# A change to a kernel

A Trainium2 kernel in raw Bass. Each change is traced through the code before it is run; then its result is given, and at the end why.

## The inputs

From the reference program:

~~~python
D_MODEL = 1024
BATCH = 1
SEQ = 512
DEPTH = 2
DEC_BATCH = 8
DEC_SEQ = 1
PAST_LEN = 1024
PAGE_SIZE = 128
N_MIXERS = 2
N_CONV_LAYERS = (DEPTH + 1) // 2
N_ATTN_LAYERS = DEPTH // 2
SC_WIDTH = 3
GROUPS = ((128, 1), (512, 4), (2048, 16))
N_GROUPS = len(GROUPS)
H_SLOT = 8
HEAD_DIM = 64
ATTN_WIDTH = H_SLOT * HEAD_DIM
QKV_WIDTH = N_GROUPS * 3 * ATTN_WIDTH
N_BUCKETS = 32
MAX_DISTANCE = 2048
QB = 128
D_FF = 2816
FFN_CONV_WIDTH = 3
EPS = 1e-6
SCALE = HEAD_DIM ** -0.5
NEG = -1e30
kernel_name = 'hybrid_shortconv_dilated_swa_convffn_step'
_drawn_inputs = setup_inputs
def setup_inputs(seed: int = 0) -> dict:
    key = jax.random.key(seed)
    ks = jax.random.split(key, 24)
    def nrm(k, shape, scale):
        return scale * jax.random.normal(k, shape, jnp.float32)
    buf = [min(win, PAST_LEN) for win, _ in GROUPS]
    return {
        'x_prompt': nrm(ks[0], (BATCH, SEQ, D_MODEL), 1.0),
        'x_sample': nrm(ks[1], (DEC_BATCH, DEC_SEQ, D_MODEL), 1.0),
        'state_sc_conv': nrm(ks[2], (N_CONV_LAYERS, DEC_BATCH, SC_WIDTH - 1, D_MODEL), 1.0),
        'cache_kv_d1': nrm(ks[3], (N_ATTN_LAYERS, DEC_BATCH, buf[0], 2, H_SLOT, HEAD_DIM), 1.0),
        'cache_kv_d4': nrm(ks[4], (N_ATTN_LAYERS, DEC_BATCH, buf[1], 2, H_SLOT, HEAD_DIM), 1.0),
        'cache_kv_d16': nrm(ks[5], (N_ATTN_LAYERS, DEC_BATCH, buf[2], 2, H_SLOT, HEAD_DIM), 1.0),
        'state_ffn_conv': nrm(ks[6], (DEPTH, DEC_BATCH, FFN_CONV_WIDTH - 1, D_FF), 1.0),
        'norm_mix': 1.0 + nrm(ks[7], (DEPTH, D_MODEL), 0.02),
        'norm_ffn': 1.0 + nrm(ks[8], (DEPTH, D_MODEL), 0.02),
        'sc_w_in': nrm(ks[9], (N_CONV_LAYERS, D_MODEL, 3 * D_MODEL), D_MODEL ** -0.5),
        'sc_conv_w': nrm(ks[10], (N_CONV_LAYERS, SC_WIDTH, D_MODEL), SC_WIDTH ** -0.5),
        'sc_w_out': nrm(ks[11], (N_CONV_LAYERS, D_MODEL, D_MODEL), D_MODEL ** -0.5),
        'attn_w_qkv': nrm(ks[12], (N_ATTN_LAYERS, D_MODEL, QKV_WIDTH), D_MODEL ** -0.5),
        'attn_q_norm': 1.0 + nrm(ks[13], (N_ATTN_LAYERS, HEAD_DIM), 0.02),
        'attn_k_norm': 1.0 + nrm(ks[14], (N_ATTN_LAYERS, HEAD_DIM), 0.02),
        'attn_w_out': nrm(ks[15], (N_ATTN_LAYERS, ATTN_WIDTH, D_MODEL), ATTN_WIDTH ** -0.5),
        'rel_bias': nrm(ks[16], (N_BUCKETS, N_GROUPS * H_SLOT), 0.5),
        'ffn_w_gate': nrm(ks[17], (DEPTH, D_MODEL, D_FF), D_MODEL ** -0.5),
        'ffn_w_up': nrm(ks[18], (DEPTH, D_MODEL, D_FF), D_MODEL ** -0.5),
        'ffn_conv_w': nrm(ks[19], (DEPTH, FFN_CONV_WIDTH, D_FF), FFN_CONV_WIDTH ** -0.5),
        'ffn_conv_b': nrm(ks[20], (DEPTH, D_FF), 0.02),
        'ffn_w_down': nrm(ks[21], (DEPTH, D_FF, D_MODEL), D_FF ** -0.5),
    }
def setup_inputs(seed=0):
    import zlib
    import numpy as np
    out = dict(_drawn_inputs(seed))
    spreads = {}
    factors = {'attn_q_norm': 8.0, 'attn_k_norm': 4.128, 'ffn_conv_b': 5.049}
    for name, (base, spread) in spreads.items():
        noise = np.random.default_rng([zlib.crc32(name.encode()), seed]).standard_normal(out[name].shape)
        drawn = base * np.exp(spread * noise) if base else spread * noise
        out[name] = __import__('jax').numpy.asarray(drawn.astype(out[name].dtype))
    for name, factor in factors.items():
        out[name] = (out[name] * factor).astype(out[name].dtype)
    return out
~~~

## The kernel

This version passes the check below. Parts that the changes do not touch are left out, as marked.

~~~python
import math
from contextlib import ExitStack
import numpy as np
import concourse.bass as bass
from concourse import mybir
F32 = mybir.dt.float32
F32R = mybir.dt.float32r
ALU = mybir.AluOpType
ACT = mybir.ActivationFunctionType
AX_X = mybir.AxisListType.X
P = 128
D = 1024
# ... lines 13 to 15 left out
HALF = 260
# ... lines 17 to 21 left out
DH = 64
AW = H * DH
# ... lines 24 to 37 left out
SCALE = DH ** -0.5
# ... lines 39 to 91 left out
        self.eng, self.sem, self.base = eng, sem, 0
        self.it, self.per, self.local = 0, 0, 0
    def begin(self, it=0, per=0):
        self.it, self.per, self.local = it, per, 0
# ... lines 96 to 102 left out
def build(nc, x_prompt, x_sample, state_sc, cache1, cache4, cache16, state_ffn, norm_mix, norm_ffn, sc_w_in,
# ... lines 104 to 112 left out
    with ExitStack() as ctx:
        def sb(name, shape, dt=F32):
            return ctx.enter_context(nc.sbuf_tensor(name, shape, dt))
        def sem(name):
            return ctx.enter_context(nc.semaphore(name))
# ... lines 118 to 130 left out
        sq = sv[:, 0:2 * HALF].rearrange("p (h n) -> p h n", h=2)
# ... lines 132 to 137 left out
        newh_tok = sb("newh_tok", [P, 4 * P])
        ident = sb("ident", [P, P])
        rms_ones = sb("rms_ones", [P, P])
        head_ones = sb("head_ones", [P, P])
        gq = sb("gq", [P, 2])
        small = sb("small", [P, 8])
        ACTB = 2 * FK * 2 * HALF
        with ExitStack() as same:
            yh_r = same.enter_context(nc.sbuf_tensor("yh", [P, FK, 2, HALF], F32R))[:]
            yl_r = same.enter_context(nc.sbuf_tensor("yl", [P, FK, 2, HALF], F32R))[:]
        big = sb("big", [P, ACTB])
        yh = yh_r.bitcast(F32)
        NYT = NP_
        pos = [NYT * 2 * HALF]
        def attn(cols):
            o = pos[0]
            if o < FK * 2 * HALF < o + cols:
                o = (FK + NYT) * 2 * HALF
            pos[0] = o + cols
            assert pos[0] <= ACTB, pos[0]
            return big[:, o:o + cols]
        TT = SEQ + NS
        qka = attn(2 * 6 * SEQ).rearrange("p (u t n) -> p u t n", u=2, t=6)
        qk_t = attn(2 * TT).rearrange("p (t n) -> p t n", t=2)
        inv = attn(2 * TT).rearrange("p (t n) -> p t n", t=2)
        v_t = attn(2 * SEQ).rearrange("p (t n) -> p t n", t=2)
        pos[0] = (FK + NYT) * 2 * HALF
        kv_tok = attn(2 * NG * 4 * 2 * P).rearrange("p (u g t k d) -> p u g t k d", u=2, g=NG, t=4, k=2)
        tb = attn(2 * TBW).rearrange("p (j n) -> p j n", j=2)
        lg = attn(6 * P)
        pr = attn(6 * P)
        o32 = t1
        skv = sb("skv", [P, 3, NS, P])
        samp = sb("samp", [P, 3 * NG, NS])
        row_q = sb("row_q", [NG * NS, P])
        row_kv = sb("row_kv", [2 * NG * NS, P])
        rb = sb("rb", [NB + 1, NG * H])
        acc = ctx.enter_context(nc.psum_tensor("acc", [P, 2, 2, 512], F32))
        M = ctx.enter_context(nc.psum_tensor("M", [P, 2, 512], F32))
        N = ctx.enter_context(nc.psum_tensor("N", [P, 2, 512], F32))
        chunk_loaded = [sem(f"chunk_loaded{s}") for s in range(4)]
        hi_done = sem("hi_done")
        split_done = sem("split_done")
        chunk_used = sem("chunk_used")
        acc_free = sem("acc_free")
        dve_chain = sem("dve_chain")
        act_chain = sem("act_chain")
        x_in = [sem(f"x_in{i}") for i in range(2)]
        xs_arrived = sem("xs_arrived")
        gain_rows_in = sem("gain_rows_in")
        rows_in = sem("rows_in")
        gains_in = sem("gains_in")
        rb_in = sem("rb_in")
        pool_set = sem("pool_set")
        setup_t = sem("setup_t")
        params_ready = sem("params_ready")
        gain_ready = sem("gain_ready")
        xt_ready = sem("xt_ready")
        x_ready = sem("x_ready")
        h_ready = sem("h_ready")
        sq_ready = sem("sq_ready")
        hl_ready = sem("hl_ready")
        ssq_ready = sem("ssq_ready")
        ms_ready = sem("ms_ready")
        r_ready = sem("r_ready")
        u_ready = sem("u_ready")
        c0_ready = sem("c0_ready")
        rows_kept = sem("rows_kept")
        conv_done = sem("conv_done")
        silu_ready = sem("silu_ready")
        y_ready = sem("y_ready")
        yh_ready = sem("yh_ready")
        yl_ready = sem("yl_ready")
        rows_t = sem("rows_t")
        rows_tok = sem("rows_tok")
        vec_mm = sem("vec_mm")
        vec_sb = sem("vec_sb")
        vec_out = sem("vec_out")
        tab_out = sem("tab_out")
        tb_in = sem("tb_in")
        qk_ready = sem("qk_ready")
        qsq_ready = sem("qsq_ready")
        qms_ready = sem("qms_ready")
        inv_ready = sem("inv_ready")
        norm_ready = sem("norm_ready")
        s_ready = sem("s_ready")
        softmax_steps = sem("softmax_steps")
        neg_ready = sem("neg_ready")
        e_ready = sem("e_ready")
        p_ready = sem("p_ready")
        pt_ready = sem("pt_ready")
        pt_act = sem("pt_act")
        pt_dve = sem("pt_dve")
        o_ready = sem("o_ready")
        o_kept = sem("o_kept")
        kt_ready = sem("kt_ready")
        vt_ready = sem("vt_ready")
        kt_kept = sem("kt_kept")
        vt_kept = sem("vt_kept")
        kv_out = sem("kv_out")
        rowq_t = sem("rowq_t")
        rowq_kept = sem("rowq_kept")
        rowq_out = sem("rowq_out")
        row_t = sem("row_t")
        row_kept = sem("row_kept")
        row_out = sem("row_out")
        hots_in = sem("hots_in")
        samp_rb = sem("samp_rb")
        skv_in = [sem(f"skv_in{i}") for i in range(3)]
        last_q_in = [sem(f"last_q_in{i}") for i in range(2)]
        last_k_in = sem("last_k_in")
        last_v_in = sem("last_v_in")
        samp_prod = sem("samp_prod")
        samp_lt = sem("samp_lt")
        samp_l = sem("samp_l")
        samp_m = sem("samp_m")
        samp_e = sem("samp_e")
        samp_p = sem("samp_p")
        samp_pt = sem("samp_pt")
        samp_pts = sem("samp_pts")
        samp_v = sem("samp_v")
        ys_hi = sem("ys_hi")
        ys_lo = sem("ys_lo")
        wo3_in = sem("wo3_in")
        wo3_hi = sem("wo3_hi")
        wo3_lo = sem("wo3_lo")
        wo_used = sem("wo_used")
        fin_t = sem("fin_t")
        fin_s = sem("fin_s")
        fin_xs = sem("fin_xs")
        out_done = sem("out_done")
        copied = sem("copied")
        stages, at = [], (0, 0, [0] * 4)
        for per_body, iters, tiles in ((12, 2, 12), (4, 2, 4), (4, FK // 2, 4), (12, 2, 4),
                                       (9 * NP_, 1, 9 * NP_), (8, 1, 8), (4, FK // 2, 4), (12, 2, 4)):
            stages.append(Stage(*at, per_body, iters, tiles))
            at = stages[-1].end()
        S_IN, S_OUT, S_GU0, S_DN0, S_QKV, S_WO, S_GU1, S_DN1 = stages
        DN_CUT = ((0, 8), (8, 15), (15, 22))
        def split_tiles(st, it, c):
            if (st is S_WO and it == 0) or (st is S_QKV and it == 1):
                return NP_ - 1
            return DK
        def kmajor(w):
            return w.rearrange("(k p) n -> p k n", p=P)
        SLOT = NS * P
        def free_slot(i):
            o = 6 * P + i * SLOT
            return held[:, o:o + SLOT].rearrange("p (b d) -> p b d", b=NS)
        def skey(ps, g):
            return free_slot(0) if ps == NP_ - 1 and g == 2 else skv[:, (0, 2, 0)[g]]
        def squery(ps, g):
            return free_slot(g) if ps == NP_ - 1 and g else skv[:, 1]
        def sval(ps, g):
            return skv[:, (1, 2, 0)[g]] if ps < NP_ - 1 else free_slot(NG + g)
        PT = (lg[:, 0:4 * P], lg[:, 4 * P:6 * P])
        PT_LAST = (held[:, 0:4 * P], held[:, 4 * P:6 * P])
        W = 2 * NS
        sl, lt = u[0:W, 2:2 + NSC], u[:, 2 + NSC:2 + NSC + NG * W].rearrange("p (g m) -> p g m", g=NG)
        se, pts = cv[0:W, 0:NSC], cv[:, NSC:NSC + NG * W].rearrange("p (g m) -> p g m", g=NG)
        hots = y32[0:NB].rearrange("p h n -> p (h n)")[:, 0:NSC + 2]
        rbs = newh[0:NB, 0:NG * NP_ * W].rearrange("p (g q b h) -> p g q b h", g=NG, q=NP_, b=NS)
        def logit_parts(bank):
            return (bank[0:W, 0, HALF:HALF + P], bank[0:W, 1, HALF:HALF + P], bank[0:W, 1, HALF + P:HALF + P + SK[2]])
        wo_h = yh_r[:, NYT:NYT + 2].rearrange("p f h n -> p (f h n)")[:, 0:DK * P].rearrange("p (m n) -> p m n", m=DK)
        wo_l = yl_r[:, NYT:NYT + 2].rearrange("p f h n -> p (f h n)")[:, 0:DK * P].rearrange("p (m n) -> p m n", m=DK)
# ... lines 304 to 315 left out
        def _(sp):
# ... lines 317 to 343 left out
            for i in range(2):
                sp.dma_start(gq[i * DH:(i + 1) * DH, 0:1], q_norm.rearrange("o d -> d o")).then_inc(gains_in, 16)
                sp.dma_start(gq[i * DH:(i + 1) * DH, 1:2], k_norm.rearrange("o d -> d o")).then_inc(gains_in, 16)
# ... lines 347 to 383 left out
            def weights(cc):
# ... lines 385 to 387 left out
                elif cc < 9 * NP_ + DK:
# ... lines 389 to 402 left out
            def pair_rows_out(p):
                sp.wait_ge(vt_kept, 3 * p + 3)
                sp.wait_ge(kt_kept, 3 * p + 3)
                cols = slice(p * P, (p + 1) * P)
# ... lines 407 to 420 left out
            def sample_loads(ps, c):
# ... lines 422 to 429 left out
                elif c == 1:
# ... lines 431 to 433 left out
                elif c == 2:
# ... lines 435 to 440 left out
                elif c == 3:
# ... lines 442 to 445 left out
                elif c == 4:
# ... lines 447 to 497 left out
        def _(pool):
            pool.memset(ident[:], 0.0).then_inc(pool_set, 1)
            pool.memset(rms_ones[:], 1.0 / D).then_inc(pool_set, 1)
            pool.memset(head_ones[:], 0.0).then_inc(pool_set, 1)
# ... lines 502 to 504 left out
            for i in range(2):
                pool.wait_ge(pool_set, 4 + i)
                s = slice(i * DH, i * DH + DH)
                pool.memset(head_ones[s, s], 1.0 / DH).then_inc(pool_set, 1)
# ... lines 509 to 512 left out
            with pool.Fori(0, NS) as b:
                n = 0
                for g, rows, pieces, desc in plan:
                    for i in range(pieces):
                        pool.wait_ge(chunk_used, b * 24 + (8 + 5 * n))
                        n += 1
                        lo = i * rows * row
                        pool.dma_start(
                            flat_out[g][bass.ds(b, 1), lo:lo + rows * row].rearrange("o (a c) -> (o a) c", a=desc),
                            flat_in[g][bass.ds(b, 1), lo + row:lo + row + rows * row]
# ... lines 523 to 544 left out
        UNITS = [(hh_, c) for hh_ in range(2) for c in range(NCLS)]
# ... lines 546 to 548 left out
        def _(act):
# ... lines 550 to 568 left out
            def gained(norm, m, n):
# ... lines 570 to 577 left out
                nc.scalar.activation(sq, x[:, bass.ds(m, 1)].rearrange("p o h n -> p (o h) n"),
# ... lines 579 to 653 left out
            def rows_out(layer):
# ... lines 655 to 658 left out
                for j in range(4):
                    lo, hi = j * nt, (j + 1) * nt
                    if lo < ns:
                        n = min(hi, ns) - lo
                        act.dma_start(srows[lo:lo + n, :], newh_tok[0:n, j * P:(j + 1) * P]).then_inc(out_done, 16)
                    if hi > ns:
                        a = max(lo, ns)
                        act.dma_start(prows[a - ns:hi - ns, :], newh_tok[a - lo:nt, j * P:(j + 1) * P]) \
# ... lines 667 to 687 left out
            def pt_copy(n, pt=PT):
                act.wait_ge(pt_ready, n + 1)
                nc.scalar.activation(pt[0], N[:, 0, :], ACT.Copy).then_inc(pt_act, 1)
            def head_rms(q):
# ... lines 692 to 695 left out
                ch.after(nc.scalar.activation(t, N[:, :, 0:HALF], ACT.Ln, bias=small[:, 7:8]))
                nc.scalar.activation(t, t, ACT.Exp, scale=-0.5).then_inc(inv_ready, 1)
            def keep_v(p, g):
# ... lines 699 to 701 left out
                nc.scalar.activation(kv_tok[:, p % 2, g, :, 1, :], N[:, 0, :].rearrange("p (t d) -> p t d", t=4),
# ... lines 703 to 722 left out
            def sample_y(ps, bank):
                act.wait_ge(samp_v, ps + 1)
                for h2 in range(2):
                    s = slice(h2 * DH, h2 * DH + DH)
                    last = nc.scalar.activation(yh_r[s, ps, :, HP:HALF],
                                                bank[s, 1, HALF + h2:HALF + W:2].rearrange("p (h n) -> p h n", h=2),
                                                ACT.Copy)
                last.then_inc(ys_hi, 1)
            for cc in range(9 * NP_):
# ... lines 732 to 749 left out
                elif c:
                    head_rms(p * 6 + 2 * (c // 3) + c % 3 - 1)
                step(S_QKV, 0, cc)
                if c % 3 < 2:
                    q = p * 6 + 2 * (c // 3) + c % 3
                    act.wait_ge(qk_ready, q + 1)
                    nc.scalar.activation(sq, qk_t[:, q % 2, :].rearrange("p (h n) -> p h n", h=2),
# ... lines 757 to 788 left out
        def _(dve):
# ... lines 790 to 801 left out
            def gained(norm, m, n, last=False):
# ... lines 803 to 810 left out
                V.tensor_tensor(ssq[:], ssq[:], sq, ALU.add).then_inc(ssq_ready, 1)
            def rms(norm):
                dve.wait_ge(ms_ready, 2 * norm + 1)
                V.tensor_scalar(r[:], N[:, :, 0:HALF], EPS, None, ALU.add).then_inc(ms_ready, 1)
# ... lines 815 to 841 left out
            V.tensor_copy(params[:, 0:7 * DK], N[:, 1, 0:7 * DK]).then_inc(params_ready, 1)
            V.tensor_copy(x[:, :, :, HP:HALF],
                          N[:, 1, 64:64 + DK * NS].rearrange("p (m h n) -> p m h n", m=DK, h=2))
# ... lines 845 to 854 left out
            for v in range(DK):
                it, j = v // 4, v % 4
                for c, dst in enumerate((bb[:], cc_[:], xx)):
# ... lines 858 to 863 left out
                    if v == 0 and c == 1:
                        dve.wait_ge(setup_t, 2)
                        V.tensor_copy(params[:, 7 * DK:NPC], N[:, 0, 0:8 * FK])
                        V.tensor_copy(hist_sc[:].rearrange("p x f -> p (x f)"), N[:, 0, 8 * FK:8 * FK + P])
                        V.tensor_copy(hist_ffn[:, 0].rearrange("p x f -> p (x f)"), N[:, 1, 0:16 * FK]) \
# ... lines 869 to 880 left out
                if v == 0:
                    dve.wait_ge(setup_t, 3)
                    V.tensor_copy(hist_ffn[:, 1].rearrange("p x f -> p (x f)"), N[:, 1, 0:16 * FK]) \
# ... lines 884 to 887 left out
            def rows_flush(n):
                dve.wait_ge(rows_t, n + 1)
                if n == 0:
                    V.tensor_copy(newh_tok[:, 0:P], N[:, 1, 0:P])
                    V.tensor_copy(newh_tok[0:16, P:2 * P], N[0:16, 1, P:2 * P]).then_inc(rows_tok, 1)
                else:
                    dve.wait_ge(out_done, 16 * (2 if n == 1 else 7 + 2 * NG))
                    nt = 18 * FK // 4
                    V.tensor_copy(newh_tok[0:nt, :], N[0:nt, 1, :]).then_inc(rows_tok, 1)
            for m in range(DK):
# ... lines 898 to 901 left out
                if m == 1:
# ... lines 903 to 905 left out
                    V.tensor_copy(vec_sb_t[:, 1024:1536], N[0:H, 0, :]).then_inc(vec_sb, 1)
# ... lines 907 to 955 left out
            def unit_pt(n, pt=PT):
                dve.wait_ge(pt_ready, n + 1)
                V.tensor_copy(pt[1], N[:, 1, 0:256]).then_inc(pt_dve, 1)
            def unit_o(n, bank=M):
                h2, cls = UNITS[n % 8]
                dve.wait_ge(o_ready, n + 1)
                s = slice(h2 * DH, h2 * DH + DH)
                dst = o32[s].rearrange("p h n -> p (h n)")[:, 0:SEQ].rearrange("p (i c) -> p i c", c=NCLS)[:, :, cls]
                V.tensor_copy(dst, bank[s, 1, 2 * P:3 * P]).then_inc(o_kept, 1)
            def unit_softmax(n, between=None):
                h2, cls = UNITS[n % 8]
# ... lines 967 to 969 left out
                ch.after(V.tensor_tensor_reduce(out=lg[:, 0:512], in0=M[:, 0, :], in1=tb[:, h2, b0:b0 + SEQ],
# ... lines 971 to 973 left out
                V.tensor_tensor_reduce(out=lg[:, 512:768], in0=M[:, 1, 0:256], in1=tb[:, h2, T0W:TBW],
# ... lines 975 to 1028 left out
            def keep_k(p, g):
# ... lines 1030 to 1032 left out
                V.tensor_copy(kv_tok[:, p % 2, g, :, 0, :], N[:, 1, :].rearrange("p (t d) -> p t d", t=4))                     .then_inc(kt_kept, 1)
# ... lines 1034 to 1053 left out
            def sample_max(ps, bank):
                dve.wait_ge(samp_l, ps + 1)
                for g, part in enumerate(logit_parts(bank)):
# ... lines 1057 to 1068 left out
            def sample_y(ps, bank):
                dve.wait_ge(ys_hi, ps + 1)
                for h2 in range(2):
                    s = slice(h2 * DH, h2 * DH + DH)
                    last = V.tensor_tensor(yl_r[s, ps, :, HP:HALF],
                                           bank[s, 1, HALF + h2:HALF + W:2].rearrange("p (h n) -> p h n", h=2),
# ... lines 1075 to 1122 left out
            for n in range(8):
                def between(n=n):
                    if n:
                        unit_o(n0 + n - 1, N)
# ... lines 1127 to 1146 left out
            unit_o(n0 + 7, N)
            pair_y(p)
            sample_y(p, acc[:, 1])
            def last_residual(m):
# ... lines 1151 to 1153 left out
                V.tensor_tensor(x[:, m], (M, N)[m % 2][:, :, 0:HALF], x[:, m], ALU.add).then_inc(x_ready, 1)
# ... lines 1155 to 1166 left out
            for t in range(4):
                dve.wait_ge(fin_t, t + 1)
                V.tensor_copy(ytok[:, t, :].rearrange("p (h n) -> p h n", h=2), (M, N)[t % 2][:]) \
# ... lines 1170 to 1173 left out
        def _(pe):
            T = nc.tensor
            def transpose(out, in_):
                k = in_.shape[0]
                return T.transpose(out, in_, ident[0:k, 0:k])
            def products(st, it, c, par, nk, xh, xl, k0, first, last, inserts=None, free_d=2):
                g = st.chunk(it, c)
                pe.wait_ge(split_done, g + 5)
                for k in range(nk):
                    if inserts and k in inserts:
                        inserts[k]()
                    for n, (w, a) in enumerate(((wh, xh), (wh, xl), (wl, xh))):
                        for h2 in range(2):
                            ins = T.matmul(acc[:, par, h2, 0:HALF], w[c % 2][:, k, :], a[:, k0 + k, h2, :],
# ... lines 1188 to 1192 left out
            def mean_square(norm):
                pe.wait_ge(ssq_ready, (norm + 1) * DK + 1)
                for h2 in range(2):
                    ins = T.matmul(N[:, h2, 0:HALF], rms_ones[:], ssq[:, h2, :], start=True, stop=True)
# ... lines 1197 to 1203 left out
            def k_step(dst, c, k, xh, xl, first, last):
                for n, (w, a) in enumerate(((wh, xh), (wh, xl), (wl, xh))):
                    for h2 in range(2):
                        ins = T.matmul(dst[:, h2, 0:HALF], w[c % 2][:, k, :], a[:, k, h2, :],
# ... lines 1208 to 1211 left out
            transpose(N[:, 1, 0:7 * DK], rows[0:7 * DK, 0, :])
            pe.wait_ge(xs_arrived, 16)
            for m in range(DK):
                ins = transpose(N[:, 1, 64 + m * NS:64 + (m + 1) * NS], xs_in[:, m * P:(m + 1) * P])
# ... lines 1216 to 1246 left out
            for k in range(DK):
                if k == 4:
                    pe.wait_ge(ms_ready, 2)
                    pe.wait_ge(rows_in, 16 * 11)
                    for i in range(2):
                        transpose(N[:, 0, i * 4 * FK:(i + 1) * 4 * FK], rows[0:4 * FK, 1 + i, :])
                    transpose(N[:, 0, 8 * FK:8 * FK + P], rows[:, 3, :])
                    for j in range(3):
                        n = min(P, 16 * FK - j * P)
                        ins = transpose(N[:, 1, j * P:j * P + n], rows[0:n, 4 + j, :])
# ... lines 1257 to 1259 left out
            def state_rows():
                pe.wait_ge(params_ready, 2)
                for j in range(3):
                    n = min(P, 16 * FK - j * P)
                    ins = transpose(N[:, 1, j * P:j * P + n], rows[0:n, 7 + j, :])
# ... lines 1265 to 1275 left out
                for k in range(DK - 1):
                    k_step(acc[:, c], c, k, yh_r, yl_r, k == 0, False)
            pe.wait_ge(yl_ready, DK)
            for c in range(2):
                k_step(acc[:, c], c, DK - 1, yh_r, yl_r, False, True).then_inc(chunk_used, 1)
            pe.wait_ge(rows_kept, DK + 1)
            pe.wait_ge(params_ready, 3)
            transpose(N[:, 1, 0:P], newh[:, 0:P])
            transpose(N[0:16, 1, P:2 * P], newh[:, P:P + 16]).then_inc(rows_t, 1)
            pe.wait_ge(rb_in, 32)
            pe.wait_ge(gain_ready, 1)
            for g, lo, out in ((0, 0, M[0:H, 0, :]), (0, 512, M[0:H, 1, :]),
                               (1, V0, N[0:H, 0, 0:256]), (2, V0 + 256, N[0:H, 0, 256:512])):
                w = out.shape[-1]
                ins = T.matmul(out, rb[:, g * H:(g + 1) * H], hotb[:, lo:lo + w], start=True, stop=True)
            ins.then_inc(vec_mm, 1)
            for c in range(2, 4):
                free_acc(S_OUT, 0, c)
                products(S_OUT, 0, c, c % 2, DK, yh_r, yl_r, 0, True, True)
            for c in range(4):
                free_acc(S_OUT, 1, c)
                products(S_OUT, 1, c, c % 2, DK, yh_r, yl_r, 0, True, True)
            pe.wait_ge(rows_tok, 1)
            pe.wait_ge(vec_sb, 1)
            def ffn(layer, gu, dn, y0, norm):
                for c in range(4) if norm is not None else (2, 3):
                    free_acc(gu, 0, c)
                    products(gu, 0, c, c % 2, DK, hh, hl, 0, True, True, first_chunk(norm) if c == 0 else None)
                with pe.Fori(1, FK // 2) as it:
                    for c in range(4):
                        free_acc(gu, it, c)
                        products(gu, it, c, c % 2, DK, hh, hl, 0, True, True)
                pe.wait_ge(rows_kept, DK + (layer + 1) * FK + 1)
                nt = 18 * FK // 4
                for j in range(4):
                    ins = transpose(N[0:nt, 1, j * P:(j + 1) * P], newh[:, j * nt:(j + 1) * nt])
                ins.then_inc(rows_t, 1)
                with pe.Fori(0, 2) as it:
                    for c in range(12):
                        k0, k1 = DN_CUT[c % 3]
                        if c % 3 == 0:
                            free_acc(dn, it, c // 3)
                        waits = {}
                        if c < 3:
                            waits[0] = lambda n=min(k1, FK - 1): pe.wait_ge(yl_ready, y0 + n)
                        if c == 2:
                            waits[FK - 1 - k0] = lambda: pe.wait_ge(yl_ready, y0 + FK)
                        products(dn, it, c, (c // 3) % 2, k1 - k0, yh_r, yl_r, k0, c % 3 == 0, c % 3 == 2, waits)
                pe.wait_ge(rows_tok, layer + 2)
            ffn(0, S_GU0, S_DN0, DK, 1)
            def unit_logits(n):
                h2, cls = UNITS[n % 8]
                k = qka[:, (n // 8) % 2]
                s = slice(h2 * DH, h2 * DH + DH)
                cq = slice(cls * P, (cls + 1) * P)
                if n:
                    pe.wait_ge(neg_ready, n)
                T.matmul(M[:, 0, :], k[s, 0, cq], k[s, 1, :], start=True, stop=True)
                T.matmul(M[:, 1, 0:P], k[s, 2, cq], k[s, 3, cq], start=True, stop=True)
                T.matmul(M[:, 1, P:2 * P], k[s, 4, cq], k[s, 5, cq], start=True, stop=True).then_inc(s_ready, 1)
            def unit_transpose(n):
                pe.wait_ge(p_ready, n + 1)
                for j in range(6):
                    ins = transpose(N[:, j // 4, (j % 4) * P:(j % 4 + 1) * P], pr[:, j * P:(j + 1) * P])
                ins.then_inc(pt_ready, 1)
            def unit_values(n, bank=M, pt=PT):
                h2, cls = UNITS[n % 8]
                v = kv_tok[:, (n // 8) % 2, :, :, 1]
                if n:
                    pe.wait_ge(o_kept, n)
                pe.wait_ge(pt_act, n + 1)
                pe.wait_ge(pt_dve, n + 1)
                s = slice(h2 * DH, h2 * DH + DH)
                out = bank[s, 1, 2 * P:3 * P]
                T.matmul(out, v[:, 1, cls, s], pt[1][:, 0:P], start=True, stop=False)
                T.matmul(out, v[:, 2, cls, s], pt[1][:, P:2 * P], start=False, stop=False)
                for t in range(4):
                    lo, hi = 32 * t, min(32 * t + 64, P)
                    ins = T.matmul(out[:, lo:hi], v[:, 0, t, s], pt[0][:, t * P + lo:t * P + hi],
                                   start=False, stop=(t == 3))
# ... lines 1356 to 1363 stand in the diff
                    if p or c > 1:
                        pe.wait_ge(vt_kept, 3 * p + c // 3)
                        pe.wait_ge(kt_kept, 3 * p + c // 3)
                else:
                    pe.wait_ge(inv_ready, 6 * p + 2 * (c // 3) + (1 if c % 3 == 2 else 0))
            def kv_transpose(p, g):
                pe.wait_ge(acc_free, S_QKV.tile(0, 9 * p + 3 * g + 2) + 3)
                for t in range(4):
                    ins = transpose(N[:, 0, t * P:(t + 1) * P], v_t[:, (3 * p + g) % 2, t * P:(t + 1) * P])
                ins.then_inc(vt_ready, 1)
                pe.wait_ge(norm_ready, 6 * p + 2 * g + 2)
                for t in range(4):
                    ins = transpose(N[:, 1, t * P:(t + 1) * P], qka[:, p % 2, 2 * g + 1, t * P:(t + 1) * P])
                ins.then_inc(kt_ready, 1)
            def query_row_transpose(ps, bank):
                transpose(bank[0:NG * NS, 0, HALF:HALF + P],
                          samp[:, 0:NG].rearrange("p t b -> p (t b)")).then_inc(rowq_t, 1)
            def row_transpose(ps, bank):
                transpose(bank[0:2 * NG * NS, 0, HALF:HALF + P],
                          samp[:, NG:3 * NG].rearrange("p t b -> p (t b)")).then_inc(row_t, 1)
            def sample_logits(ps, bank):
                if ps == 0:
                    pe.wait_ge(samp_rb, 1)
                    pe.wait_ge(hots_in, 16 * 5)
                else:
                    pe.wait_ge(ys_lo, ps)
                pe.wait_ge(samp_lt, 3 * ps + 3)
                for g, part in enumerate(logit_parts(bank)):
                    n = NBACK[g] + (1 if g == 2 else 0)
                    T.matmul(part[:, 0:n], rbs[:, g, ps].rearrange("p b h -> p (b h)"),
                             hots[:, SCOL[g]:SCOL[g] + n], start=True, stop=False)
                    if g == 2:
                        for j in range(2):
                            T.matmul(part[:, n:n + 2], rbs[:, j, ps].rearrange("p b h -> p (b h)"),
                                     hots[:, NSC - 2 + 2 * j:NSC + 2 * j], start=False, stop=False)
                    ins = T.matmul(part, lt[0:SK[g], g, :], ident[0:SK[g], 0:SK[g]], start=False, stop=True)
                ins.then_inc(samp_l, 1)
            def sample_probs(ps, bank):
                pe.wait_ge(samp_p, ps + 1)
                for g in range(NG):
                    n = SK[g]
                    ins = transpose(bank[0:n, 0, HALF + g * W:HALF + (g + 1) * W], se[:, SCOL[g]:SCOL[g] + n])
                ins.then_inc(samp_pt, 1)
            def sample_values(ps, bank, b0, b1):
                if b0 == 0:
                    pe.wait_ge(samp_pts, ps + 1)
                    if ps < NP_ - 1:
                        pe.wait_ge(skv_in[1], 80 * ps + 80)
                        pe.wait_ge(skv_in[2], 32 * ps + 32)
                        pe.wait_ge(skv_in[0], 80 * ps + 80)
                    else:
                        pe.wait_ge(last_v_in, 16 * 4)
                for b in range(b0, b1):
                    for g in range(NG):
                        n = SK[g]
                        ins = T.matmul(bank[:, 1, HALF + 2 * b:HALF + 2 * b + 2], sval(ps, g)[0:n, b, :],
                                       pts[0:n, g, 2 * b:2 * b + 2], start=(g == 0), stop=(g == NG - 1))
                if b1 == NS:
                    ins.then_inc(samp_v, 1)
            for cc in range(9 * NP_):
                p, c = divmod(cc, 9)
                n0, spare = (p - 1) * 8, acc[:, 1 - cc % 2]
                def at(p=p, c=c, n0=n0, spare=spare):
                    if p and c == 0:
                        n_read(p, 0)
                        kv_transpose(p - 1, 2)
                        row_transpose(p - 1, spare)
                        pe.wait_ge(tb_in, 16 * p)
                        unit_logits(n0)
                    if p and c:
                        n_read(p, c)
                        unit_transpose(n0 + c - 1)
                        if c < 8:
                            unit_logits(n0 + c)
                        unit_values(n0 + c - 1)
                    if not p:
                        n_read(p, c)
                    if c % 3:
                        head_sums(p * 6 + 2 * (c // 3) + c % 3 - 1)
                    elif c:
# ... lines 1444 to 1481 left out
            for n in range(8):
                unit_logits(n0 + n)
                if n:
                    unit_values(n0 + n - 1, N, PT_LAST)
# ... lines 1486 to 1503 left out
            unit_values(n0 + 7, N, PT_LAST)
# ... lines 1505 to 1510 left out
            for m in range(DK):
                if m >= 2:
                    pe.wait_ge(x_ready, m + (3 * DK - 1))
                for i, (w, a) in enumerate(((wo_h, yh_r), (wo_h, yl_r), (wo_l, yh_r))):
                    for h2 in range(2):
                        ins = T.matmul((M, N)[m % 2][:, h2, 0:HALF], w[:, m, :], a[:, NP_ - 1, h2, :],
# ... lines 1517 to 1536 left out
            for t in range(4):
                if t >= 2:
                    pe.wait_ge(fin_s, t - 1)
                for k in range(DK):
                    ins = transpose((M, N)[t % 2][:, k // 4, (k % 4) * P:(k % 4 + 1) * P],
# ... lines 1542 to 1551 left out
_OUTS = [(1, SEQ, D), (NS, 1, D), (1, 1, 2, D)] + [(1, 1, min(w, SEQ), 2, H, DH) for w, _ in GROUPS] + \
    [(2, 1, 2, FF), (1, NS, 2, D)] + [(1, NS, k, 2, H, DH) for k in KEEP] + [(2, NS, 2, FF)]
def kernel(**inputs):
# ... lines 1555 to 1566 left out
    for i, shape in enumerate(_OUTS):
# ... lines 1568 to 1571 left out
~~~

## The check

Each version is built for the chip and then run in the instruction-level simulator with its race detector on. The run must end, and the outputs must be finite and agree with the reference within bounds. A version can fail by a data race, a semaphore race, a deadlock, NaN or inf, wrong values, a read of memory that it has not written, or a refusal by the build. The simulator fills memory that was never written with NaN and refuses most reads of bytes that still belong to an earlier tile. The race detector takes semaphore waits and drains, with what follows from them, as order. Queue order serves between TensorE's matmuls and transposes, except in the row-tile case below; on another engine it does not order a compute instruction's write after an earlier compute instruction's read, whatever the distance. It also counts as data races, when nothing orders them, two engines on one PSUM bank and 32-partition quadrant, reads included; two matmuls from different row tiles of one tiling mode into one bank and quadrant; and two Pool instructions in which different Q7 cores both read or both write the same 16 partitions, the cores being counted from each operand's start partition. A wait on an engine's compute instruction covers its earlier compute instructions. Most reads of SBUF or PSUM bytes last written under another tensor's name are refused, padding included.

## Change 1, to the kernel above

~~~diff
--- before.py
+++ after.py
@@ -1356,8 +1356,19 @@
                 ins.then_inc(o_ready, 1)
             def head_sums(q):
                 pe.wait_ge(qsq_ready, q + 1)
-                for h2 in range(2):
-                    ins = T.matmul(N[:, h2, 0:HALF], head_ones[:], sq[:, h2, :], start=True, stop=True)
+                lo, hi = slice(0, DH), slice(DH, P)
+                if q < 6 and q % 2 == 0:
+                    for i, (a, b) in enumerate(((lo, hi), (hi, lo))):
+                        for h2, s in enumerate((a, b)):
+                            ins = T.matmul(N[:, h2, 0:HALF], head_ones[s, :], sq[s, h2, :], start=(i == 0),
+                                           stop=(i == 1))
+                elif q < 6:
+                    for h2 in range(2):
+                        for s in (lo, hi):
+                            ins = T.matmul(N[s, h2, 0:HALF], head_ones[:, s], sq[:, h2, :], start=True, stop=True)
+                else:
+                    for h2 in range(2):
+                        ins = T.matmul(N[:, h2, 0:HALF], head_ones[:], sq[:, h2, :], start=True, stop=True)
                 ins.then_inc(qms_ready, 1)
             def n_read(p, c):
                 if c % 3 == 1:
~~~

### Trace

1. The diff has one hunk, in `head_sums(q)` on TensorE; the wait on `qsq_ready` and the final `ins.then_inc(qms_ready, 1)` stay.
   - New slices `lo` = partitions 0 to 63 and `hi` = partitions 64 to 127.
   - Branch 1, `q < 6 and q % 2 == 0`: four matmuls with 64 contraction rows, from `head_ones[s, :]` and `sq[s, h2, :]` into `N[:, h2, 0:HALF]`, with `start=(i == 0)` and `stop=(i == 1)`.
   - Branch 2, odd `q < 6`: four matmuls with 128 contraction rows and 64 output partitions, from `head_ones[:, s]` and `sq[:, h2, :]` into `N[s, h2, 0:HALF]`.
   - Branch 3, `q >= 6`: the old pair of matmuls.

2. Which q take which branch? `at` calls `head_sums(p * 6 + 2 * (c // 3) + c % 3 - 1)` when `c % 3` is nonzero. For p=0, c=1 gives q=0, c=2 gives 1, c=4 gives 2, c=5 gives 3, c=7 gives 4 and c=8 gives 5. Branch 1 runs for 0, 2, 4 and branch 2 for 1, 3, 5. From p=1, c=1, q=6, only branch 3 runs. The line after it in `at`, `elif c:`, handles c=3 and 6, and is not touched.

3. Shapes and start partitions. `N` is `[P, 2, 512]` in F32, so `N[:, 0, :]` is one 2 KiB bank and `N[:, 1, :]` the next. HALF is 260, so each output takes 260 of 512 columns and fits a bank. In branch 1 both inputs start at partition 0 or both at 64, giving row position 0 or 64 with 128 output columns. Those starts are legal, and `unit_logits` already uses 64-row F32 operands through `k[s, ...]`. In branch 2 the outputs start at partition 0 or 64, which are legal column positions. No operand is a new kind for TensorE.

4. Are the input bytes written? `pool.memset(head_ones[:], 0.0)` covers the whole tensor, and the loop writes 1/64 into the two diagonal blocks `head_ones[s, s]`. Each new slice lies inside these bytes. The ScalarE square writes `sq` on all 128 partitions, and `pe.wait_ge(qsq_ready, q + 1)` still stands before every branch. No unwritten read arises here.

5. Arithmetic of branch 1. Per bank the old result is the sum over 128 rows. The new one splits it into rows 0 to 63 and 64 to 127. Bank 0 gets `lo` with start, then `hi` without. Bank 1 gets `hi` with start, then `lo` without. On output partitions 0 to 63 the `hi` part is a product with zeros, and the other way round. If the four ran in program order, the flags would clear, overwrite and then add, and the values would be right. Order is a separate matter.

6. Arithmetic of branch 2. `head_ones[:, lo]` has 128 rows and 64 columns, so its product gives output partitions 0 to 63; `hi` gives 64 to 127. Each output is a complete sum with `start=True`. Does the second start destroy the first result in the same bank? The Trainium skill's PSUM page says that a starting matmul clears only status bits, over the quadrants it writes. `lo` covers quadrants 0 and 1, `hi` covers 2 and 3. Both also span all 128 contraction rows, so they differ by column tile only, in disjoint partitions. Branch 2 is sound.

7. Are the four matmuls of branch 1 ordered where they share a bank? For q=0 they are, in issue order:
   - A: rows 0 to 63, bank `N[:, 0]`, start.
   - B: rows 64 to 127, bank `N[:, 1]`, start.
   - C: rows 64 to 127, bank `N[:, 0]`, stop.
   - D: rows 0 to 63, bank `N[:, 1]`, stop.

   A and B use different row tiles and different banks, so that pair does not meet. B and C, like A and D, share a row tile. A and C write the same 260 columns of bank 0 on all four quadrants from different row tiles. B and D do the same in bank 1.

8. Does anything order A before C? Between them stands only B, with no `wait_ge` and no increment. The sole increment is `ins.then_inc(qms_ready, 1)` on D, after all four. The order of the loops puts one matmul between A and C, and the swap of `(lo, hi)` into `(hi, lo)` makes C follow B in its own row tile, not A. Queue order is excluded across row tiles by the check. The skill's PSUM page likewise states that different row tiles may not access one bank at the same time, that software must synchronise them, and that such writes raise a collision or give wrong sums. The tiling mode is one and the same for A and C, 64 rows by 128 columns. The pair is a race.

9. How do older 64-row matmuls compare? In `unit_logits(n)` all three use the same `s`, and `h2` changes only between units, after `pe.wait_ge(neg_ready, n)`, which needs DVE to have progressed past the earlier product. A wait stands between row tiles there. Branch 1 has none inside one call.

10. Other accesses around N. `n_read` still precedes `head_sums` in `at`, and the branches write the same columns of the same two banks as before. The wait on `qms_ready` counts one increment per q, as before, so no counter drifts and no deadlock appears. The lines of `head_rms` before the Ln are left out, but its Ln read of `N[:, :, 0:HALF]` is the same access as before.

11. Weighing. Branch 2 closes, operands are legal, bytes are written and counts hold. Branch 1 leaves A against C and B against D unordered in one bank and all its quadrants, and it is met at q=0, the first `head_sums` of the attention layer, on every schedule. In program order the simulator's values would be right, so the forecast is a data race report for a PSUM bank shared by two row tiles.

Verdict before the run: it fails with a data race (chance of passing: 5 in 100).

### Result

The version failed with a data race.

~~~text
PsumBankConflict: PSUM bank conflict (core 0): PE WRITE(N) and the earlier PE WRITE(N) both use PSUM bank 6, partitions 0-31, and nothing orders them: the earlier instruction is PE instruction #4837 and engine PE is only synchronized with PE instructions through #4818. PSUM collision: two Tensor Engine matmuls from different row tiles (stationary operands at SBUF partitions 0 and 64, tiling mode 64x128) write the same PSUM bank quadrant (partitions 0-127 and 0-127) without ordering. The PE array runs different row tiles of one tiling mode concurrently; on trn2 this is NRT error 1004 (PSUM_COLLISION) at 4 or more fp32 columns per matmul and silently wrong sums at 1-2 columns.
Prior Instruction I-7074 :  PE Matmult wait:S[qsq_ready]>=1 out=[dt.float32@N_set:[[1024, 128], [1, 260]]] in=[dt.float32@sv_set:[[536, 64], [1, 260]], dt.float32@head_ones_set:[[128, 64], [1, 128]]] start_tensor_calc=True stop_tensor_calc=False tile_size=(64, 128) tile_position=(0, 0) 
Current Instruction I-7076 :  PE Matmult out=[dt.float32@N_set:[[1024, 128], [1, 260]]] in=[dt.float32@sv_set+34304:[[536, 64], [1, 260]], dt.float32@head_ones_set+8192:[[128, 64], [1, 128]]] start_tensor_calc=False stop_tensor_calc=True tile_size=(64, 128) tile_position=(64, 0) 
~~~

## Trying a fix

Steps 7 and 8 found this fault: I-7074 is A at tile position (0, 0), I-7076 is C at (64, 0), both in bank 6 in mode 64x128. A repair can make C and D wait for completion of A and B.

~~~diff
--- before.py
+++ after.py
@@ -219,4 +219,5 @@
         qsq_ready = sem("qsq_ready")
         qms_ready = sem("qms_ready")
+        half_done = sem("half_done")
         inv_ready = sem("inv_ready")
         norm_ready = sem("norm_ready")
@@ -1363,4 +1364,7 @@
                             ins = T.matmul(N[:, h2, 0:HALF], head_ones[s, :], sq[s, h2, :], start=(i == 0),
                                            stop=(i == 1))
+                        if i == 0:
+                            ins.then_inc(half_done, 1)
+                            pe.wait_ge(half_done, q // 2 + 1)
                 elif q < 6:
                     for h2 in range(2):
~~~

B increments half_done, and the wait covers A too, so C follows A in bank 0 and D follows B in bank 1. For q = 0, 2, 4 the wait needs 1, 2, 3, matching the increments, and B is already issued, so no deadlock arises. The counts of qms_ready are untouched. The next call is ordered by the inv_ready wait in n_read. The new semaphore and left-out lines bring a small risk; a pass is expected. Chance of passing: 93 in 100.

The patched version passed the check.

The run confirms that one wait between the passes clears the race report and that the added counts hold; the patched version was not run on a chip. It cures the fault and keeps both new branches, giving up the overlap of the first pass with the second. The forecast's order by `inv_ready` rests on left-out lines of `head_rms`, where a wait on `qms_ready` likely stands. The printed code shows no second place to mend.

## Why change 1 failed

The rule, given by the check and the PSUM page, is that two matmuls from different row tiles of one tiling mode may not write one bank and quadrant unordered. Before the change, `head_sums` wrote each bank once per call, with all 128 contraction rows, so there was a single row tile and nothing to add up across two.

The fault is real on a chip too: the skill page reports an error for such writes at 4 or more columns, and each matmul here has 260. This kernel was not run on a chip.

The trace in hindsight. The forecast before the first run was right. Steps 7 and 8 decided it, and they hold.

Step 9 says `neg_ready` "needs DVE to have progressed past the earlier product"; the increments of that semaphore are on left-out lines, so this rests on a guess, though the finding does not need it. Step 4's "ScalarE square" also leans on a cut line for the function name, and step 10's wait on `qms_ready` stands on a left-out line.

The pass of the patched version, which keeps the odd-q branch, settles step 6 for the simulator: column halves with 128 contraction rows raise no conflict there.

To carry over. When two matmuls from different row tiles of one tiling mode write one PSUM bank and quadrant, as the two 64-row halves of the contraction do here, check that a wait or an explicit drain orders the second after the first has completed. To the race detector, another matmul issued between them, or correct start and stop flags, gives no such order.
